# Decoder layer: relative-bias causal attention and 32-expert top-4 mixture of experts

A Trainium2 kernel in Tile, and a series of changes to it. Each change is traced through the code, then its result is given.

The kernel first runs attention over 256 rows: twelve steps project weight chunks that are split into a high and a low part, and interleave scores, softmax and transposes. A residual norm and a router follow, then a loop over 16 expert pairs gathers rows with one-hot matmuls, runs two matmul stages per expert and scatters the weighted result into `acc`. Weight chunks pass through 16 `wp` buffers and later three of `wp2`; `slot`, `done` and `prefetch` count entries in code order while Tile assigns the real slots and every semaphore. The last pair's scatter is left until after `more_blocks`, a runtime loop over blocks for experts with more than 64 rows. TensorE does the matmuls, ScalarE and VectorE evacuate PSUM and do most of the elementwise work, and the Sync and GpSimd queues carry the DMAs.

## The inputs

The reference program's inputs, by name, type and shape:

~~~text
x: float32 [1, 256, 1024]
rel_bias: float32 [32, 8]
a_w_in: float32 [1, 1024, 3072]
a_w_out: float32 [1, 1024, 1024]
b_w_in: float32 [0, 1024, 4096]
b_ln_g: float32 [0, 2048]
b_ln_b: float32 [0, 2048]
b_w_s: float32 [0, 8, 128, 128]
b_b_s: float32 [0, 8, 128]
b_w_out: float32 [0, 2048, 1024]
c_w_in: float32 [0, 1024, 3088]
c_w_gk_up: float32 [0, 16, 512]
c_b_gk: float32 [0, 512]
c_norm_g: float32 [0, 256]
c_w_out: float32 [0, 1024, 1024]
ln_g: float32 [1, 2, 1024]
ln_b: float32 [1, 2, 1024]
moe_w_router: float32 [1, 1024, 32]
moe_b_router: float32 [1, 32]
moe_w_gate_up: float32 [1, 32, 1024, 2048]
moe_b_gate_up: float32 [1, 32, 2048]
moe_w_down: float32 [1, 32, 1024, 1024]
moe_b_down: float32 [1, 32, 1024]
~~~

## The kernel

This version passes the check below.

~~~python
import itertools
import math
from contextlib import ExitStack
import numpy as np
import concourse.bass as bass
import concourse.tile as tile
from concourse import mybir
from concourse._compat import with_exitstack
F32 = mybir.dt.float32
FR = mybir.dt.float32r
BF = mybir.dt.bfloat16
I32 = mybir.dt.int32
U32 = mybir.dt.uint32
AF = mybir.ActivationFunctionType
OP = mybir.AluOpType
AX = mybir.AxisListType
PSUM = bass.MemoryType.PSUM
DRAM = bass.MemoryType.DRAM
S, D, H, DH = 256, 1024, 8, 128
NE, TOPK = 32, 4
KT = D // 128
CAP = 64
OFF = 1000.0
ALPHA = 2.0 ** 0.25
EPS = 1e-5
LIMIT = 7.0
SW_ALPHA = 1.702
NEG = -1.0e30
BUCKETS, MAX_DIST = 32, 128
W_SLOTS = 16
CONV = 4
C_ID, C_IOTA, C_E32, C_TRI, C_EV, C_CV, C_PM = 0, 128, 256, 288, 416, 512, 608
C_W = 609
def shape_consts():
    c = np.zeros((128, C_W), np.float32)
    c[:, C_ID:C_ID + 128] = np.eye(128)
    c[:, C_IOTA:C_IOTA + 128] = np.arange(128) % CAP - OFF
    c[:, C_E32:C_E32 + 32] = np.arange(32)
    c[:, C_TRI:C_TRI + 128] = np.triu(np.ones((128, 128)), 1)
    c[:, C_EV:C_EV + 96] = np.tile(np.arange(32), 3)
    c[:, C_CV:C_CV + 96] = np.repeat(CAP * np.arange(1, 4), 32)
    c[:, C_PM] = np.arange(128) % 32
    rel = np.arange(256)
    half = BUCKETS // 2
    nf = np.maximum(rel, 1).astype(np.float32)
    large = half + (np.log(nf / np.float32(half)) / np.float32(math.log(MAX_DIST / half))
                    * np.float32(BUCKETS - half)).astype(np.int32)
    bucket = np.where(rel < half, rel, np.minimum(large, BUCKETS - 1))
    onehot = (np.arange(BUCKETS)[:, None] == bucket[None, :]).astype(np.float32)
    return c, onehot
@with_exitstack
def tile_decoder_layer(ctx: ExitStack, tc, a, out):
    nc = tc.nc
    ctx.enter_context(tc.manual_schedule())
    cst = ctx.enter_context(tc.tile_pool(name="cst", bufs=1))
    wp = ctx.enter_context(tc.tile_pool(name="wp", bufs=W_SLOTS))
    dr = ctx.enter_context(tc.tile_pool(name="dr", bufs=1, space=DRAM))
    def small(name, w, p=128, dt=F32):
        return cst.tile([p, w], dt, name=name)
    c = small("c", C_W)
    h = cst.tile([128, 2, D], F32, name="h")
    posm = cst.tile([128, 2, NE], F32, name="posm")
    gates = cst.tile([128, 2, NE], F32, name="gates")
    om = small("om", 96)
    n_i = small("n_i", 1, dt=I32)
    bgu = cst.tile([96, 4, 512], BF, name="bgu")
    sel = small("sel", 32, p=96, dt=BF)
    ones = small("ones", 128)
    eps = small("eps", 1)
    ident = c[:, C_ID:C_ID + 128]
    iotam = c[:, C_IOTA:C_IOTA + 128]
    e32 = c[:, C_E32:C_E32 + 32]
    tri = c[:, C_TRI:C_TRI + 128]
    slots = [[wp, W_SLOTS, 0]]
    w_tiles = {}
    def slot(name, dt=F32):
        entry = next(v for v in reversed(slots) if v[2] < v[1])
        entry[2] += 1
        return entry[0].tile([128, 2048], dt, name=name, tag="w"), entry
    def free_slots():
        return sum(v[1] - v[2] for v in slots)
    def source(key):
        kind, e, k = key
        if kind == "in":
            return a["w_in"][e, :, k * 4:(k + 1) * 4, :]
        if kind == "out":
            return a["w_out"][k * 256:(k + 1) * 256, :].rearrange("(k p) c -> p k c", k=2)
        if kind == "gu":
            return a["w_gu"][e, k * 128:(k + 1) * 128, :].rearrange("(o p) c -> p o c", o=1)
        return a["w_dn"][e, k * 256:(k + 1) * 256, :].rearrange("(k p) c -> p k c", k=2)
    ORDER = [0, 2, 1, 3, 4, 5]
    todo = [("in", b, i) for b in ORDER for i in range(2)] + [("out", 0, j) for j in range(4)]
    for e in range(NE):
        todo += [("gu", e, k) for k in range(KT)] + [("dn", e, j) for j in range(4)]
    todo.reverse()
    reserve = [CONV]
    def fetch():
        key = todo.pop()
        src = source(key)
        t, entry = slot("w")
        nc.sync.dma_start(t.rearrange("p (k c) -> p k c", k=src.shape[1]), src)
        w_tiles[key] = t, entry
    def prefetch():
        while todo and free_slots() > reserve[0]:
            fetch()
    def take(key):
        return w_tiles[key][0]
    def done(key):
        _, entry = w_tiles.pop(key)
        entry[2] -= 1
        prefetch()
    def split(key, hi_engine, pieces=2, between=None):
        w = take(key)
        (hi, e_hi), (lo, e_lo) = slot("whi", FR), slot("wlo", FR)
        n = 2048 // pieces
        for i in range(pieces):
            s = slice(i * n, (i + 1) * n)
            hi_engine(hi[:, s], w[:, s])
            nc.vector.tensor_tensor(lo[:, s], w[:, s], hi[:, s].bitcast(F32), op=OP.subtract)
            if between:
                between(i)
        w_tiles["hi", key], w_tiles["lo", key] = (hi, e_hi), (lo, e_lo)
        done(key)
    def done_split(key):
        done(("hi", key))
        done(("lo", key))
    def act_copy(o, i):
        nc.scalar.copy(o, i)
    HALVES = (slice(0, 512), slice(512, 1024))
    class Stats:
        def __init__(self, pool, tag):
            self.st = pool.tile([128, 2, 6], F32, name=f"st_{tag}")
            self.t = pool.tile([128, 8], F32, name=f"rs_{tag}")
            self.mean, self.var, self.sd, self.v, self.u, self.rstd = (self.t[:, i:i + 1] for i in range(6))
        def add(self, i, r):
            nc.vector.bn_stats(self.st[:, i], r)
        def root(self):
            nc.vector.bn_aggr(self.t[:, 0:2], self.st.rearrange("p a b -> p (a b)"))
            nc.scalar.activation(self.sd, self.var, AF.Sqrt, bias=eps)
            nc.vector.tensor_scalar(self.v, self.var, EPS, None, op0=OP.add)
        def finish(self):
            y, u = self.rstd, self.u
            nc.vector.reciprocal(y, self.sd)
            nc.vector.scalar_tensor_tensor(u, y, y, self.v, op0=OP.mult, op1=OP.mult)
            nc.vector.tensor_scalar(u, u, -0.5, 1.5, op0=OP.mult, op1=OP.add)
            nc.vector.tensor_scalar(y, y, u, None, op0=OP.mult)
        def normal(self, r):
            nc.vector.tensor_scalar(r, r, self.mean, self.rstd, op0=OP.subtract, op1=OP.mult)
    hctx = ExitStack()
    hp = hctx.enter_context(tc.tile_pool(name="hp", bufs=1))
    pacc = hctx.enter_context(tc.tile_pool(name="pacc", bufs=4, space=PSUM))
    psc = hctx.enter_context(tc.tile_pool(name="psc", bufs=2, space=PSUM))
    p1 = hctx.enter_context(tc.tile_pool(name="p1", bufs=1, space=PSUM))
    xh = hp.tile([128, KT, S], FR, name="xh")
    xl = hp.tile([128, KT, S], FR, name="xl")
    BT = hp.tile([128, H, S], F32, name="BT")
    QT = hp.tile([128, H, S], F32, name="QT")
    KTt = hp.tile([128, H, S], F32, name="KTt")
    V = hp.tile([128, 2, D], F32, name="V")
    rb = hp.tile([32, H], F32, name="rb")
    oh = hp.tile([32, 256], F32, name="oh")
    rrow = hp.tile([H, 383], F32, name="rrow")
    wr = hp.tile([128, KT, NE], F32, name="wr")
    gb1T = hp.tile([128, 2 * KT], F32, name="gb1T")
    br = hp.tile([128, NE], F32, name="br")
    hT = KTt
    x = BT.rearrange("p h s -> p (h s)").rearrange("p (t d) -> p t d", t=2)
    gb1 = QT.rearrange("p h s -> p (h s)").rearrange("p (g d) -> p g d", g=2)
    oh_, ol_ = xh, xl
    xT, xT_entry = slot("xT")
    xT3 = xT.rearrange("p (k s) -> p k s", k=KT)
    nc.sync.dma_start(rb, a["rel_bias"])
    nc.sync.dma_start(oh, a["onehot"])
    key0 = todo.pop()
    w0, w0_entry = slot("w")
    w_tiles[key0] = w0, w0_entry
    w03 = w0.rearrange("p (k c) -> p k c", k=4)
    nc.sync.dma_start(xT3[:, 0:2], a["xT"][:, 0:2])
    for i in range(4):
        nc.sync.dma_start(w03[:, i:i + 1], source(key0)[:, i:i + 1])
        if i == 1:
            nc.sync.dma_start(xT3[:, 2:4], a["xT"][:, 2:4])
    nc.sync.dma_start(xT3[:, 4:8], a["xT"][:, 4:8])
    for _ in range(3):
        fetch()
    nc.vector.memset(eps, EPS)
    nc.vector.memset(ones, 1.0)
    nc.vector.memset(rrow[:, 0:127], NEG)
    rd = dr.tile([H, 383], F32, name="rd")
    def rel_bias():
        pr = p1.tile([128, 512], F32, name="p_tp")
        nc.tensor.matmul(pr[:H, :256], rb, oh, start=True, stop=True)
        nc.vector.tensor_copy(rrow[:, 127:383], pr[:H, :256])
        nc.sync.dma_start(rd, rrow)
        nc.sync.dma_start(BT, bass.AP(tensor=rd.tensor, offset=rd.offset,
                                      ap=[[1, 128], [383, H], [1, S]]))
    rel_bias()
    nc.sync.dma_start(c, a["consts"])
    bg, bg_entry = slot("bg")
    for i in range(3):
        nc.sync.dma_start(bg[32 * i:32 * i + 32], a["b_gu"])
    prefetch()
    def split_x(s):
        xhf, xlf = (t.rearrange("p k s -> p (k s)") for t in (xh, xl))
        nc.vector.tensor_copy(xhf[:, s], xT[:, s])
        nc.vector.tensor_tensor(xlf[:, s], xT[:, s], xhf[:, s].bitcast(F32), op=OP.subtract)
    split_x(slice(0, 512))
    split(key0, act_copy, 4, lambda i: split_x(slice(512, 1024)) if i == 1 else None)
    split_x(slice(1024, 2048))
    xT_entry[2] -= 1
    split(("in", ORDER[0], 1), act_copy)
    nc.gpsimd.dma_start(wr, a["w_r"].rearrange("(k p) e -> p k e", p=128))
    nc.gpsimd.dma_start(gb1T, a["ln1_T"])
    nc.gpsimd.dma_start(br, a["b_r"].to_broadcast([128, NE]))
    def split_bias(q):
        b = bg[:96, q * 512:(q + 1) * 512]
        bh = hp.tile([96, 512], BF, name="bh")
        for i in range(3):
            rows = slice(32 * i, 32 * i + 32)
            nc.scalar.copy(bgu[rows, q], b[rows])
            if i < 2:
                nc.scalar.copy(bh, b)
                nc.vector.tensor_tensor(b, b, bh, op=OP.subtract)
    chunks = [("in", b, i) for b in ORDER for i in range(2)] + [("out", 0, j) for j in range(4)]
    ahead = {k: n for k, n in zip(chunks, chunks[1:])}
    split_done = set(chunks[:2])
    def split_next(key):
        n = ahead.get(key)
        if n and n not in split_done:
            split_done.add(n)
            split(n, act_copy)
    def parts(key, k):
        return tuple(take((p, key)).rearrange("p (k c) -> p k c", k=k) for p in ("hi", "lo"))
    open_ps = {}
    def proj_qk(blk, i):
        key = ("in", blk, i)
        if i == 0:
            open_ps[blk] = [pacc.tile([128, 512], F32, name="acc") for _ in range(4)]
        ps = open_ps[blk]
        wh, wl = parts(key, 4)
        for k in range(4):
            for j in range(4):
                js = slice(j * 128, (j + 1) * 128)
                kk = i * 4 + k
                o = ps[j][:, :S]
                nc.tensor.matmul(o, wh[:, k, js], xh[:, kk, :], start=kk == 0, stop=False)
                nc.tensor.matmul(o, wh[:, k, js], xl[:, kk, :], start=False, stop=False)
                nc.tensor.matmul(o, wl[:, k, js], xh[:, kk, :], start=False, stop=kk == KT - 1)
        done_split(key)
    def evac(blk, dst):
        ps = open_ps[blk]
        if blk < 4:
            h0 = (blk % 2) * 4
            for j in range(4):
                (nc.scalar.copy if j % 2 else nc.vector.tensor_copy)(dst[:, h0 + j, :], ps[j][:, :S])
        else:
            c0 = (blk % 2) * 512
            nc.scalar.copy(V[:, 0, c0:c0 + 512], ps[0])
            nc.vector.tensor_copy(V[:, 1, c0:c0 + 512], ps[1])
    def proj_v(blk, i):
        key = ("in", blk, i)
        if i == 0:
            open_ps[blk] = [pacc.tile([128, 512], F32, name="acc") for _ in range(2)]
        ps = open_ps[blk]
        wh, wl = parts(key, 4)
        for k in range(4):
            for t in range(2):
                ts = slice(t * 128, (t + 1) * 128)
                kk = i * 4 + k
                nc.tensor.matmul(ps[t], xh[:, kk, ts], wh[:, k, :], start=kk == 0, stop=False)
                nc.tensor.matmul(ps[t], xh[:, kk, ts], wl[:, k, :], start=False, stop=False)
                nc.tensor.matmul(ps[t], xl[:, kk, ts], wh[:, k, :], start=False, stop=kk == KT - 1)
        done_split(key)
    P = {}
    SC = DH ** -0.5
    SPANS = ((0, 128), (128, 384))
    def scores(hh):
        ps = psc.tile([128, 512], F32, name="sc")
        nc.tensor.matmul(ps[:, 0:128], QT[:, hh, 0:128], KTt[:, hh, 0:128], start=True, stop=True)
        nc.tensor.matmul(ps[:, 128:384], QT[:, hh, 128:256], KTt[:, hh, :], start=True, stop=True)
        P[hh] = ps
    def softmax(hh):
        ps = P[hh]
        p = hp.tile([128, 384], F32, name="p", bufs=4)
        st = hp.tile([128, 8], F32, name="sst", bufs=4)
        for t, (lo, hi) in enumerate(SPANS):
            nc.vector.scalar_tensor_tensor(p[:, lo:hi], ps[:, lo:hi], SC, BT[:, hh, :hi - lo][:, ::-1],
                                           op0=OP.mult, op1=OP.add)
        for t, (lo, hi) in enumerate(SPANS):
            nc.vector.tensor_reduce(st[:, t:t + 1], p[:, lo:hi], axis=AX.X, op=OP.max, negate=True)
        for t, (lo, hi) in enumerate(SPANS):
            nc.scalar.activation(p[:, lo:hi], p[:, lo:hi], AF.Exp, bias=st[:, t:t + 1],
                                 accum_out=st[:, 2 + t:3 + t])
        P[hh] = p, st
    def softmax_norm(hh):
        p, st = P[hh]
        nc.vector.reciprocal(st[:, 4:6], st[:, 2:4])
        for t, (lo, hi) in enumerate(SPANS):
            nc.vector.tensor_scalar(p[:, lo:hi], p[:, lo:hi], st[:, 4 + t:5 + t], None, op0=OP.mult)
    def p_transpose(hh):
        p, st = P.pop(hh)
        ps = p1.tile([128, 512], F32, name="p_tp")
        for i in range(3):
            s = slice(i * 128, (i + 1) * 128)
            nc.tensor.transpose(ps[:, s], p[:, s], ident)
        nc.scalar.copy(QT[:, hh, :], ps[:, :256])
        nc.scalar.copy(KTt[:, hh, :128], ps[:, 256:384])
    def pv(hh):
        ps = psc.tile([128, 512], F32, name="sc")
        d0 = hh * 128
        nc.tensor.matmul(ps[:, 0:256], V[:, 0, d0:d0 + 128], QT[:, hh, :], start=True, stop=False)
        nc.tensor.matmul(ps[:, 128:256], V[:, 1, d0:d0 + 128], KTt[:, hh, :128], start=False, stop=True)
        nc.scalar.copy(oh_[:, hh, :], ps[:, 0:256])
        nc.vector.tensor_tensor(ol_[:, hh, :], ps[:, 0:256], oh_[:, hh, :].bitcast(F32), op=OP.subtract)
    score_at = {4: [0], 5: [1], 6: [2], 7: [3], 8: [4, 5], 9: [6], 10: [7]}
    trans_at = {6: [0], 7: [1], 8: [2], 9: [3], 10: [4, 5], 11: [6, 7]}
    for n in range(12):
        blk, i = ORDER[n // 2], n % 2
        last = n == 11
        split_next(("in", blk, i))
        if 1 <= n <= 4:
            split_bias(n - 1)
        if n == 4:
            bg_entry[2] -= 1
        for hh in score_at.get(n - 1, []):
            softmax(hh)
        (proj_qk if blk < 4 else proj_v)(blk, i)
        if last:
            for hh in score_at.get(n - 1, []):
                softmax_norm(hh)
        if i == 1:
            evac(blk, QT if blk < 2 else KTt)
        if not last:
            for hh in score_at.get(n - 1, []):
                softmax_norm(hh)
        for hh in score_at.get(n, []):
            scores(hh)
        for hh in trans_at.get(n, []):
            p_transpose(hh)
    nc.gpsimd.dma_start(x, a["x"].rearrange("(t p) d -> p t d", p=128))
    nc.vector.tensor_scalar(sel, e32[:96], c[:96, C_PM:C_PM + 1], None, op0=OP.is_equal)
    for hh in range(8):
        pv(hh)
        if hh == 3:
            split_next(("out", 0, 0))
    nc.gpsimd.dma_start(gb1[:, 0, :], a["ln_g"][0:1, :].to_broadcast([128, D]))
    nc.gpsimd.dma_start(gb1[:, 1, :], a["ln_b"][0:1, :].to_broadcast([128, D]))
    r = [V[:, t, :] for t in range(2)]
    M = small("M", 2 * NE).rearrange("p (t e) -> p t e", t=2)
    lg = small("lg", 2 * NE).rearrange("p (t e) -> p t e", t=2)
    m8 = small("m8", 16).rearrange("p (t e) -> p t e", t=2)
    nc.scalar.preload_act_table(AF.Sqrt)
    stats = [Stats(hp, f"a{t}") for t in range(2)]
    o_ps = [[pacc.tile([128, 512], F32, name="acc") for _ in range(2)] for _ in range(2)]
    def out_part(j, t, cbs):
        wo = parts(("out", 0, j), 2)
        ts = slice(t * 128, (t + 1) * 128)
        for q in range(2):
            hh = 2 * j + q
            wh, wl = (w[:, q] for w in wo)
            for cb in cbs:
                nc.tensor.matmul(o_ps[t][cb], oh_[:, hh, ts], wh[:, HALVES[cb]], start=hh == 0, stop=False)
                nc.tensor.matmul(o_ps[t][cb], oh_[:, hh, ts], wl[:, HALVES[cb]], start=False, stop=False)
            for cb in cbs:
                nc.tensor.matmul(o_ps[t][cb], ol_[:, hh, ts], wh[:, HALVES[cb]], start=False, stop=hh == H - 1)
    def residual(t, cb):
        rc = r[t][:, HALVES[cb]]
        nc.vector.scalar_tensor_tensor(rc, x[:, t, HALVES[cb]], ALPHA, o_ps[t][cb], op0=OP.mult, op1=OP.add)
        stats[t].add(cb, rc)
    def norm_T(t):
        for q in range(2):
            pt = psc.tile([128, 512], F32, name="sc")
            for k in range(4):
                kk = q * 4 + k
                nc.tensor.transpose(pt[:, k * 128:(k + 1) * 128], r[t][:, kk * 128:(kk + 1) * 128], ident)
            for k in range(4):
                kk = q * 4 + k
                o, i = hT[:, kk, t * 128:(t + 1) * 128], pt[:, k * 128:(k + 1) * 128]
                g, b = gb1T[:, kk:kk + 1], gb1T[:, KT + kk:KT + kk + 1]
                if t == 1 and k % 2:
                    nc.vector.tensor_scalar(o, i, g, b, op0=OP.mult, op1=OP.add)
                else:
                    nc.scalar.activation(o, i, AF.Identity, scale=g, bias=b)
    def gain_shift(t, eng):
        eng.tensor_tensor(h[:, t], r[t], gb1[:, 0], op=OP.mult)
        eng.tensor_tensor(h[:, t], h[:, t], gb1[:, 1], op=OP.add)
    for j in range(2):
        split_next(("out", 0, j))
        if j == 1:
            split_next(("out", 0, 2))
            reserve[0] = 0
        for t in range(2):
            out_part(j, t, (0, 1))
        done_split(("out", 0, j))
    out_part(2, 0, (0, 1))
    out_part(3, 0, (0,))
    residual(0, 0)
    out_part(3, 0, (1,))
    residual(0, 1)
    stats[0].root()
    stats[0].finish()
    stats[0].normal(r[0])
    out_part(2, 1, (0, 1))
    done_split(("out", 0, 2))
    out_part(3, 1, (0,))
    residual(1, 0)
    norm_T(0)
    gain_shift(0, nc.gpsimd)
    out_part(3, 1, (1,))
    done_split(("out", 0, 3))
    residual(1, 1)
    stats[1].root()
    stats[1].finish()
    stats[1].normal(r[1])
    def route(t):
        pl = p1.tile([128, 512], F32, name="ov")
        for k in range(KT):
            nc.tensor.matmul(pl[:, :NE], hT[:, k, t * 128:(t + 1) * 128], wr[:, k, :],
                             start=k == 0, stop=k == KT - 1)
        nc.vector.tensor_tensor(lg[:, t], pl[:, :NE], br, op=OP.add)
        i8 = small(f"i8{t}", 8, dt=U32)
        nc.vector.max(m8[:, t], lg[:, t])
        nc.vector.max_index(i8, m8[:, t], lg[:, t])
        i8f = small(f"i8f{t}", 8)
        nc.vector.tensor_copy(i8f, i8)
        eq = hp.tile([128, TOPK, NE], F32, name="eq")
        nc.vector.tensor_tensor(eq, e32[:, None, :].to_broadcast([128, TOPK, NE]),
                                i8f[:, 0:TOPK, None].to_broadcast([128, TOPK, NE]), op=OP.is_equal)
        nc.vector.tensor_reduce(M[:, t], eq.rearrange("p k e -> p e k"), axis=AX.X, op=OP.add)
        pp = p1.tile([128, 512], F32, name="p_tp")
        if t == 1:
            nc.tensor.matmul(pp[:, :NE], ones, M[:, 0], start=True, stop=False)
        nc.tensor.matmul(pp[:, :NE], tri, M[:, t], start=t == 0, stop=True)
        nc.vector.scalar_tensor_tensor(posm[:, t], M[:, t], -OFF, pp[:, :NE], op0=OP.mult, op1=OP.add)
    def gate_weights(t):
        E = small(f"E{t}", NE)
        zs = small(f"zs{t}", 4)
        nc.vector.tensor_scalar(zs[:, 0:1], m8[:, t, 0:1], -1.0, None, op0=OP.mult)
        nc.scalar.activation(E, lg[:, t], AF.Exp, bias=zs[:, 0:1])
        nc.vector.scalar_tensor_tensor(E, E, 1.0, M[:, t], op0=OP.mult, op1=OP.mult,
                                       accum_out=zs[:, 1:2])
        nc.vector.reciprocal(zs[:, 2:3], zs[:, 1:2])
        nc.vector.tensor_scalar(gates[:, t], E, zs[:, 2:3], None, op0=OP.mult)
    route(0)
    norm_T(1)
    gain_shift(1, nc.vector)
    route(1)
    hctx.close()
    wp2 = ctx.enter_context(tc.tile_pool(name="wp2", bufs=3, reuse_waits="tile"))
    mp = ctx.enter_context(tc.tile_pool(name="mp", bufs=1, reuse_waits="tile"))
    pm = ctx.enter_context(tc.tile_pool(name="pm", bufs=1, space=PSUM, reuse_waits="tile"))
    slots.append([wp2, 3, 0])
    acc = mp.tile([128, 2, D], F32, name="accu")
    bd, bd_entry = slot("bd")
    bdn, gT = bd[:NE, :D], bd[:NE, D:D + S]
    nc.gpsimd.dma_start(bdn, a["b_dn"])
    prefetch()
    def tp_tile():
        return pm.tile([128, 512], F32, name="tp", bufs=3)
    def pair_onehots(e):
        shape = [128, 2, 2, CAP]
        OH = mp.tile(shape, F32, name="OH")
        io = iotam[:, None, :].rearrange("p o (s c) -> p o s c", s=2).to_broadcast(shape)
        po = posm[:, :, e:e + 2][:, :, :, None].to_broadcast(shape)
        nc.vector.tensor_tensor(OH, io, po, op=OP.is_equal)
        return OH
    def pair_gates(e, OH):
        Gd = mp.tile([128, 2, 2, 2, CAP], F32, name="Gd")
        for s in range(2):
            gb = gates[:, :, e + s:e + s + 1].to_broadcast([128, 2, CAP])
            for cb in range(2):
                nc.vector.tensor_tensor(Gd[:, cb, :, s ^ cb, :], OH[:, :, s, :], gb, op=OP.mult)
        return Gd
    def pair_gather(OH):
        xg = mp.tile([128, KT, 2 * CAP], F32, name="xg")
        def quarter(q):
            ps = tp_tile()
            for k in range(4):
                kk = q * 4 + k
                for t in range(2):
                    nc.tensor.matmul(ps[:, k * 128:(k + 1) * 128], h[:, t, kk * 128:(kk + 1) * 128],
                                     OH[:, t].rearrange("p s c -> p (s c)"), start=t == 0, stop=t == 1)
            nc.scalar.copy(xg[:, q * 4:q * 4 + 4, :], ps.rearrange("p (k c) -> p k c", k=4))
        return xg, quarter
    def stage1(xg, chunk, onehot_e, after):
        hgu = [pm.tile([128, 512], F32, name=n) for n in ("hg", "hu")]
        for i in range(2):
            for s in range(2):
                nc.tensor.matmul(hgu[i][s * 64:(s + 1) * 64], onehot_e, bgu[:, 2 * i + s, :],
                                 start=True, stop=False)
        for k in range(KT):
            w = chunk(k)
            for i in range(2):
                for s in range(2):
                    q = 2 * i + s
                    nc.tensor.matmul(hgu[i][s * 64:(s + 1) * 64], xg(k), w[:, q * 512:(q + 1) * 512],
                                     start=False, stop=k == KT - 1)
            after(k)
        return hgu
    def swiglu(hgu):
        g7 = mp.tile([128, 512], F32, name="g7")
        sg = mp.tile([128, 512], F32, name="sg")
        u7 = mp.tile([128, 512], F32, name="u7")
        nc.vector.tensor_scalar(g7, hgu[0], LIMIT, None, op0=OP.min)
        nc.scalar.activation(sg, g7, AF.Sigmoid, scale=SW_ALPHA)
        nc.vector.tensor_scalar(u7, hgu[1], LIMIT, -LIMIT, op0=OP.min, op1=OP.max)
        nc.vector.tensor_tensor(g7, g7, sg, op=OP.mult)
        nc.vector.scalar_tensor_tensor(u7, u7, 1.0, g7, op0=OP.add, op1=OP.mult)
        return u7
    def act_T(act):
        ps = tp_tile()
        for j in range(4):
            nc.tensor.transpose(ps[:, j * 128:(j + 1) * 128], act[:, j * 128:(j + 1) * 128], ident)
        aT = mp.tile([128, 4, 2, CAP], F32, name="aT")
        nc.scalar.copy(aT, ps.rearrange("p (j s c) -> p j s c", j=4, s=2))
        return aT
    def stage2(aT, chunk, swap, Y, after):
        y_ps = pm.tile([128, 512], F32, name="yp")
        for j in range(4):
            w = chunk(j).rearrange("p (k c) -> p k c", k=2)
            for k in range(2):
                kk = 2 * j + k
                for s in range(2):
                    nc.tensor.matmul(y_ps[s * 64:(s + 1) * 64], aT[:, kk % 4, kk // 4, :],
                                     w[:, k, HALVES[s ^ swap]], start=kk == 0, stop=kk == KT - 1)
            after(j)
        for s in range(2):
            nc.scalar.copy(Y[s * 64:(s + 1) * 64, s ^ swap, :], y_ps[s * 64:(s + 1) * 64])
    def pair_slots_T(Gd, GT=None):
        ps = tp_tile()
        for cb in range(2):
            for t in range(2):
                i = 2 * cb + t
                nc.tensor.transpose(ps[:, i * 128:(i + 1) * 128],
                                    Gd[:, cb, t].rearrange("p s c -> p (s c)"), ident)
        if GT is None:
            GT = mp.tile([128, 2, 2, 128], F32, name="GT")
        nc.scalar.copy(GT, ps.rearrange("p (b t c) -> p b t c", b=2, t=2))
        return GT
    def add_acc(t, cb, po):
        d = acc[:, t, HALVES[cb]]
        nc.vector.tensor_tensor(d, po, d, op=OP.add)
    def pair_scatter(GT, Y, t):
        for cb in range(2):
            po = pm.tile([128, 512], F32, name="o", bufs=2)
            nc.tensor.matmul(po, GT[:, cb, t, :], Y[:, cb, :], start=True, stop=True)
            add_acc(t, cb, po)
    def start_acc():
        ps = tp_tile()
        for t in range(2):
            nc.tensor.transpose(ps[:NE, t * 128:(t + 1) * 128], gates[:, t], ident)
        nc.scalar.copy(gT, ps[:NE, :256])
        for t in range(2):
            for cs in HALVES:
                po = pm.tile([128, 512], F32, name="o", bufs=2)
                nc.tensor.matmul(po, gT[:, t * 128:(t + 1) * 128], bdn[:, cs], start=True, stop=True)
                nc.vector.scalar_tensor_tensor(acc[:, t, cs], h[:, t, cs], ALPHA, po,
                                               op0=OP.mult, op1=OP.add)
    def overflow_list():
        cn = tp_tile()
        for t in range(2):
            nc.tensor.matmul(cn[:, :NE], ones, M[:, t], start=t == 0, stop=t == 1)
        cnt = small("cnt", NE)
        nc.scalar.copy(cnt, cn[:, :NE])
        fl = small("fl", 96)
        one96 = small("one96", 96)
        nc.vector.memset(one96, 1.0)
        nc.vector.tensor_tensor(fl.rearrange("p (k e) -> p k e", k=3),
                                cnt[:, None, :].to_broadcast([128, 3, NE]),
                                c[:, C_CV:C_CV + 96].rearrange("p (k e) -> p k e", k=3), op=OP.is_gt)
        nc.vector.tensor_tensor_scan(om, one96, fl, 0.0, op0=OP.mult, op1=OP.add)
        nc.vector.tensor_copy(n_i, om[:, 95:96])
        nc.vector.tensor_tensor(om, om, fl, op=OP.mult)
    def y_tile():
        return mp.tile([128, 2, 512], F32, name="Y", bufs=2)
    def spread_gain():
        row, gb2 = slot("row")[0], slot("gb2")[0]
        nc.sync.dma_start(row[0:1, :D], a["ln_g"][1:2, :])
        nc.sync.dma_start(row[0:1, D:], a["ln_b"][1:2, :])
        for i in range(4):
            ps = tp_tile()
            s = slice(i * 512, (i + 1) * 512)
            nc.tensor.matmul(ps, ones[0:1, :], row[0:1, s], start=True, stop=True)
            nc.scalar.copy(gb2[:, s], ps)
        return gb2
    def more_blocks():
        bufs = itertools.cycle([slot("lw")[0] for _ in range(4)])
        spare = slot("spare")[0]
        Y2 = spare[:, :1024].rearrange("p (b c) -> p b c", b=2)
        GT2 = spare[:, 1024:1536].rearrange("p (b t c) -> p b t c", b=2, t=2)
        itn = small("itn", 1)
        nc.vector.memset(itn, 1.0)
        n_reg = nc.values_load(n_i[0:1, 0:1], min_val=0, max_val=15,
                               skip_runtime_bounds_check_because="1024 choices fill at most 15 further blocks")
        with tc.For_i(0, n_reg, 1):
            ev = mp.tile([128, 96], F32, name="ev")
            ec = mp.tile([128, 2], F32, name="ec")
            for i, col in enumerate((C_EV, C_CV)):
                nc.vector.scalar_tensor_tensor(ev, om, itn, c[:, col:col + 96], op0=OP.is_equal, op1=OP.mult,
                                               accum_out=ec[:, i:i + 1])
            nc.vector.tensor_scalar(itn, itn, 1.0, None, op0=OP.add)
            ei = mp.tile([128, 1], I32, name="ei")
            nc.vector.tensor_copy(ei, ec[:, 0:1])
            e_reg = nc.values_load(ei[0:1, 0:1], engines=[mybir.EngineType.SP], min_val=0, max_val=NE - 1,
                                   skip_runtime_bounds_check_because="a sum of one expert's number at most")
            one_e = mp.tile([128, NE], F32, name="one_e")
            nc.vector.tensor_scalar(one_e, e32, ec[:, 0:1], None, op0=OP.is_equal)
            pg = mp.tile([128, 4], F32, name="pg")
            scr = mp.tile([128, NE], F32, name="scr")
            for t in range(2):
                nc.vector.scalar_tensor_tensor(scr, posm[:, t], 1.0, one_e, op0=OP.mult, op1=OP.mult,
                                               accum_out=pg[:, t:t + 1])
                nc.vector.scalar_tensor_tensor(scr, gates[:, t], 1.0, one_e, op0=OP.mult, op1=OP.mult,
                                               accum_out=pg[:, 2 + t:3 + t])
            nc.vector.tensor_scalar(pg[:, 0:2], pg[:, 0:2], ec[:, 1:2], None, op0=OP.subtract)
            sel_e = mp.tile([96, 1], BF, name="sel_e")
            nc.vector.tensor_scalar(sel_e, c[:96, C_PM:C_PM + 1], ec[:96, 0:1], None, op0=OP.is_equal)
            OH = mp.tile([128, 2, 2, CAP], F32, name="OH")
            Gd = mp.tile([128, 2, 2, 2, CAP], F32, name="Gd")
            for t in range(2):
                for s in range(2):
                    nc.vector.tensor_scalar(OH[:, t, s], iotam[:, :CAP], pg[:, t:t + 1], None, op0=OP.is_equal)
                    for cb in range(2):
                        nc.vector.tensor_scalar(Gd[:, cb, t, s], iotam[:, :CAP], pg[:, t:t + 1], pg[:, 2 + t:3 + t],
                                                op0=OP.is_equal, op1=OP.mult)
            xg, quarter = pair_gather(OH)
            quarter(0)
            quarter(1)
            def load(key_src, k):
                t = next(bufs)
                nc.sync.dma_start(t.rearrange("p (k c) -> p k c", k=k), key_src)
                return t
            def gu_chunk(k):
                return load(a["w_gu"][bass.ds(e_reg, 1), k * 128:(k + 1) * 128, :].rearrange("o p c -> p o c"), 1)
            def dn_chunk(j):
                return load(a["w_dn"][bass.ds(e_reg, 1), j * 256:(j + 1) * 256, :]
                            .rearrange("o (k p) c -> p (o k) c", k=2), 2)
            hgu = stage1(lambda k: xg[:, k, :CAP], gu_chunk, sel_e.to_broadcast([96, CAP]), lambda k: None)
            act = swiglu(hgu)
            GT = pair_slots_T(Gd, GT2)
            aT = act_T(act)
            stage2(aT, dn_chunk, 0, Y2, lambda j: None)
            for t in range(2):
                for cb in range(2):
                    po = pm.tile([128, 512], F32, name="o", bufs=2)
                    q = slice(cb * 64, (cb + 1) * 64)
                    nc.tensor.matmul(po, GT[q, cb, t, :], Y2[q, cb, :], start=True, stop=True)
                    add_acc(t, cb, po)
    OH = pair_onehots(0)
    xg, quarter = pair_gather(OH)
    quarter(0)
    quarter(1)
    for t in range(2):
        gate_weights(t)
    nc.scalar.preload_act_table(AF.Sigmoid)
    Gd = pair_gates(0, OH)
    GT = Y = None
    for p in range(NE // 2):
        ahead_pair = p + 1 < NE // 2
        Y_old, Y = Y, y_tile()
        for s in range(2):
            e = 2 * p + s
            hgu = stage1(lambda k: xg[:, k, s * CAP:(s + 1) * CAP], lambda k: take(("gu", e, k)),
                         sel[:, e:e + 1].to_broadcast([96, CAP]), lambda k: done(("gu", e, k)))
            if s and ahead_pair:
                OH = pair_onehots(e + 1)
            act = swiglu(hgu)
            if GT is not None:
                pair_scatter(GT, Y_old, s)
            elif p == 0:
                (overflow_list if s else start_acc)()
                if s:
                    bd_entry[2] -= 1
                    prefetch()
            if s and ahead_pair:
                xg, quarter = pair_gather(OH)
                quarter(0)
            aT = act_T(act)
            if s:
                GT = pair_slots_T(Gd)
                if ahead_pair:
                    quarter(1)
                    Gd = pair_gates(e + 1, OH)
            if e == NE - 2:
                gb2 = spread_gain()
            stage2(aT, lambda j: take(("dn", e, j)), s, Y, lambda j: done(("dn", e, j)))
    more_blocks()
    nc.scalar.preload_act_table(AF.Sqrt)
    stats = [Stats(mp, f"b{t}") for t in range(2)]
    for t in range(2):
        for cb in range(2):
            po = pm.tile([128, 512], F32, name="o", bufs=2)
            nc.tensor.matmul(po, GT[:, cb, t, :], Y[:, cb, :], start=True, stop=True)
            add_acc(t, cb, po)
            stats[t].add(cb, acc[:, t, HALVES[cb]])
        stats[t].root()
    for t, eng in enumerate((nc.gpsimd, nc.vector)):
        stats[t].finish()
        stats[t].normal(acc[:, t])
        for s in HALVES:
            o = h[:, t, s]
            eng.tensor_tensor(o, acc[:, t, s], gb2[:, :D][:, s], op=OP.mult)
            eng.tensor_tensor(o, o, gb2[:, D:][:, s], op=OP.add)
            nc.sync.dma_start(out[t * 128:(t + 1) * 128, s], o)
def kernel(**inputs):
    import concourse.bacc as bacc
    from concourse.bass_utils import run_bass_kernel_spmd
    def arr(name):
        return np.asarray(inputs[name])
    x = arr("x")[0]
    consts, onehot = shape_consts()
    w_in = arr("a_w_in")[0].reshape(KT, 128, 6, 512).transpose(2, 1, 0, 3)
    arrays = {
        "x": x,
        "xT": x.T.reshape(KT, 128, S).transpose(1, 0, 2),
        "rel_bias": arr("rel_bias"),
        "w_in": w_in,
        "w_out": arr("a_w_out")[0],
        "ln_g": arr("ln_g")[0],
        "ln_b": arr("ln_b")[0],
        "ln1_T": np.concatenate([arr(n)[0, 0].reshape(KT, 128).T for n in ("ln_g", "ln_b")], axis=1),
        "w_r": arr("moe_w_router")[0],
        "b_r": arr("moe_b_router"),
        "w_gu": arr("moe_w_gate_up")[0],
        "b_gu": arr("moe_b_gate_up")[0],
        "w_dn": arr("moe_w_down")[0],
        "b_dn": arr("moe_b_down")[0],
        "consts": consts,
        "onehot": onehot,
    }
    arrays = {f"in_{k}": np.ascontiguousarray(v) for k, v in arrays.items()}
    nc = bacc.Bacc("TRN2", target_bir_lowering=False, num_devices=1)
    aps = {k[3:]: nc.dram_tensor(k, v.shape, mybir.dt.from_np(v.dtype), kind="ExternalInput").ap()
           for k, v in arrays.items()}
    out = nc.dram_tensor("out_0", (S, D), F32, kind="ExternalOutput").ap()
    with tile.TileContext(nc) as tc:
        tile_decoder_layer(tc, aps, out)
    res = run_bass_kernel_spmd(nc, [arrays], core_ids=[0])
    return res.results[0]["out_0"].reshape(1, S, D)
~~~

## The check

Each version is built for the chip and then run in the instruction-level simulator with its race detector on. The run must end, and the outputs must be finite and agree with the reference within bounds. A version can fail by a data race (a PSUM bank conflict among them), a semaphore race, a deadlock, NaN or inf, wrong values, a read of memory that it has not written, or a refusal by the build. The simulator fills memory that was never written with NaN and refuses most reads of bytes that still belong to an earlier tile. Tile gives a tile its slot at its first write; tiles of one tag take their slots in the order in which the code first writes them, while other ready work may be reordered; a deadlock over slots is found when the kernel is built.

## Change 1, to the kernel above

~~~diff
--- before.py
+++ after.py
@@ -637,9 +637,9 @@
                             .rearrange("o (k p) c -> p (o k) c", k=2), 2)
             hgu = stage1(lambda k: xg[:, k, :CAP], gu_chunk, sel_e.to_broadcast([96, CAP]), lambda k: None)
             act = swiglu(hgu)
-            GT = pair_slots_T(Gd, GT2)
+            GT = pair_slots_T(Gd)
             aT = act_T(act)
-            stage2(aT, dn_chunk, 0, Y2, lambda j: None)
+            stage2(aT, dn_chunk, 0, Y, lambda j: None)
             for t in range(2):
                 for cb in range(2):
                     po = pm.tile([128, 512], F32, name="o", bufs=2)
~~~

Inside the loop of `more_blocks`, the transposed gates now go to a new `GT` tile from `mp` and the expert output to the pair loop's `Y`, where `GT2` and `Y2` in `spare` were used. Two things are to be checked: whether the single `GT` slot of `mp` is free when the loop writes its tile, and whether `Y` holds the last pair's rows when the final scatter reads it.

`GT` of `mp` has one buffer. Within the pair loop that is enough: both `pair_scatter(GT, Y_old, s)` calls of a pair stand before its `GT = pair_slots_T(Gd)`. The sixteenth pair's tile is read elsewhere, by the four `nc.tensor.matmul(po, GT[:, cb, t, :], Y[:, cb, :], start=True, stop=True)` after `more_blocks()`.

Without `GT2`, `pair_slots_T` makes another `GT` tile inside the runtime loop. One slot, one holder: its copy needs the old tile released, and the release needs those four matmuls. They cannot come forward, because their `po` tiles have the tag `o`, first written in code order, behind the loop's four `o` tiles. The loop's four come from matmuls that read the new `GT`. The circle is closed, so the build finds no order.

`Y` needs no new slot, but `stage2` overwrites expert 30's rows in it before the final scatter, and the loop's matmul still reads `Y2[q, cb, :]`, which nothing writes. The overwriting of `Y` is a fault of execution; slots are assigned in the build, which stops first.

Verdict: it deadlocks.

Result: the version deadlocked.

~~~text
DeadlockException: Deadlock detected!
Tile GT_5278 (needed by I-5151, BassTileLoopBlock from kernel.py::595) is waiting for a slot of tag 'GT' (without tag= or offset=, a tile's tag is its name) of pool 'mp' (bufs=1); all of that tag's slots are held by GT_5116.
If the tiles on a line above must be live at the same time, raise bufs= for their tag or give some of them another tag.
  line 736, in kernel: with tile.TileContext(nc) as tc:
~~~

## Change 2, to the kernel above

~~~diff
--- before.py
+++ after.py
@@ -196,9 +196,6 @@
                                       ap=[[1, 128], [383, H], [1, S]]))
     rel_bias()
     nc.sync.dma_start(c, a["consts"])
-    bg, bg_entry = slot("bg")
-    for i in range(3):
-        nc.sync.dma_start(bg[32 * i:32 * i + 32], a["b_gu"])
     prefetch()
     def split_x(s):
         xhf, xlf = (t.rearrange("p k s -> p (k s)") for t in (xh, xl))
@@ -213,14 +210,16 @@
     nc.gpsimd.dma_start(gb1T, a["ln1_T"])
     nc.gpsimd.dma_start(br, a["b_r"].to_broadcast([128, NE]))
     def split_bias(q):
-        b = bg[:96, q * 512:(q + 1) * 512]
+        bg = hp.tile([96, 512], F32, name="bg")
         bh = hp.tile([96, 512], BF, name="bh")
         for i in range(3):
+            nc.gpsimd.dma_start(bg[32 * i:32 * i + 32], a["b_gu"][:, q * 512:(q + 1) * 512])
+        for i in range(3):
             rows = slice(32 * i, 32 * i + 32)
-            nc.scalar.copy(bgu[rows, q], b[rows])
+            nc.scalar.copy(bgu[rows, q], bg[rows])
             if i < 2:
-                nc.scalar.copy(bh, b)
-                nc.vector.tensor_tensor(b, b, bh, op=OP.subtract)
+                nc.scalar.copy(bh, bg)
+                nc.vector.tensor_tensor(bg, bg, bh, op=OP.subtract)
     chunks = [("in", b, i) for b in ORDER for i in range(2)] + [("out", 0, j) for j in range(4)]
     ahead = {k: n for k, n in zip(chunks, chunks[1:])}
     split_done = set(chunks[:2])
@@ -320,8 +319,6 @@
         split_next(("in", blk, i))
         if 1 <= n <= 4:
             split_bias(n - 1)
-        if n == 4:
-            bg_entry[2] -= 1
         for hh in score_at.get(n - 1, []):
             softmax(hh)
         (proj_qk if blk < 4 else proj_v)(blk, i)
~~~

The bias `b_gu` is no longer held whole in a `wp` slot; `split_bias` loads each 512-column quarter into a `[96, 512]` `hp` tile `bg` through the GpSimd queue. Two things are to be checked: whether `hp` with `bg` fits in SBUF beside `wp` and `cst`, and whether each quarter's load into the one `bg` buffer follows the last read of the quarter before.

`wp` takes 16 × 8,192 = 131,072 bytes of a partition and `cst`, each tile rounded up to 32 bytes, 18,240. `hp` holds six tiles of 8,192 bytes (`xh`, `xl`, `BT`, `QT`, `KTt`, `V`), four `p` buffers of 1,536 and 5,664 bytes of smaller tiles, together 60,960. `bg` adds 2,048. The sum is 212,320. The Trainium skill's page "SBUF — State Buffer" gives 224 KiB less a 16 KiB descriptor scratch, about 208 KiB, so the pools fit.

`split_bias` runs at steps 1 to 4 and makes one `bg` tile per call. Its first accesses are the three GpSimd loads; its last is `nc.scalar.copy(bgu[rows, q], bg[rows])` at `i` = 2, after two subtractions. Tile releases a tile after all its accessors, and there is one buffer, so the next quarter's first load waits for that copy. A quarter's copies and subtractions need its own loads, each other and the one `bh` buffer, which the quarter before gives up after its second subtraction; in front of the bias loads the GpSimd queue has only the loads of `wr`, `gb1T` and `br`. No circle forms.

Verdict: it passes the check.

Result: the version passed the check.

## Change 3, to the kernel above

~~~diff
--- before.py
+++ after.py
@@ -67,6 +67,7 @@
     sel = small("sel", 32, p=96, dt=BF)
     ones = small("ones", 128)
     eps = small("eps", 1)
+    gbT = small("gbT", 4 * KT)
     ident = c[:, C_ID:C_ID + 128]
     iotam = c[:, C_IOTA:C_IOTA + 128]
     e32 = c[:, C_E32:C_E32 + 32]
@@ -161,7 +162,6 @@
     oh = hp.tile([32, 256], F32, name="oh")
     rrow = hp.tile([H, 383], F32, name="rrow")
     wr = hp.tile([128, KT, NE], F32, name="wr")
-    gb1T = hp.tile([128, 2 * KT], F32, name="gb1T")
     br = hp.tile([128, NE], F32, name="br")
     hT = KTt
     x = BT.rearrange("p h s -> p (h s)").rearrange("p (t d) -> p t d", t=2)
@@ -210,7 +210,7 @@
     xT_entry[2] -= 1
     split(("in", ORDER[0], 1), act_copy)
     nc.gpsimd.dma_start(wr, a["w_r"].rearrange("(k p) e -> p k e", p=128))
-    nc.gpsimd.dma_start(gb1T, a["ln1_T"])
+    nc.gpsimd.dma_start(gbT, a["ln_T"])
     nc.gpsimd.dma_start(br, a["b_r"].to_broadcast([128, NE]))
     def split_bias(q):
         b = bg[:96, q * 512:(q + 1) * 512]
@@ -318,9 +318,9 @@
         blk, i = ORDER[n // 2], n % 2
         last = n == 11
         split_next(("in", blk, i))
-        if 1 <= n <= 4:
-            split_bias(n - 1)
-        if n == 4:
+        if 4 <= n <= 7:
+            split_bias(n - 4)
+        if n == 7:
             bg_entry[2] -= 1
         for hh in score_at.get(n - 1, []):
             softmax(hh)
@@ -376,7 +376,7 @@
             for k in range(4):
                 kk = q * 4 + k
                 o, i = hT[:, kk, t * 128:(t + 1) * 128], pt[:, k * 128:(k + 1) * 128]
-                g, b = gb1T[:, kk:kk + 1], gb1T[:, KT + kk:KT + kk + 1]
+                g, b = gbT[:, kk:kk + 1], gbT[:, KT + kk:KT + kk + 1]
                 if t == 1 and k % 2:
                     nc.vector.tensor_scalar(o, i, g, b, op0=OP.mult, op1=OP.add)
                 else:
@@ -574,14 +574,15 @@
     def y_tile():
         return mp.tile([128, 2, 512], F32, name="Y", bufs=2)
     def spread_gain():
-        row, gb2 = slot("row")[0], slot("gb2")[0]
-        nc.sync.dma_start(row[0:1, :D], a["ln_g"][1:2, :])
-        nc.sync.dma_start(row[0:1, D:], a["ln_b"][1:2, :])
+        gb2 = slot("gb2")[0]
         for i in range(4):
             ps = tp_tile()
-            s = slice(i * 512, (i + 1) * 512)
-            nc.tensor.matmul(ps, ones[0:1, :], row[0:1, s], start=True, stop=True)
-            nc.scalar.copy(gb2[:, s], ps)
+            for k in range(4):
+                kk = 4 * i + k
+                dg = mp.tile([128, 128], F32, name="dg", bufs=2)
+                nc.vector.tensor_scalar(dg, ident, gbT[:, 2 * KT + kk:2 * KT + kk + 1], None, op0=OP.mult)
+                nc.tensor.matmul(ps[:, k * 128:(k + 1) * 128], ones, dg, start=True, stop=True)
+            nc.scalar.copy(gb2[:, i * 512:(i + 1) * 512], ps)
         return gb2
     def more_blocks():
         bufs = itertools.cycle([slot("lw")[0] for _ in range(4)])
@@ -718,7 +719,8 @@
         "w_out": arr("a_w_out")[0],
         "ln_g": arr("ln_g")[0],
         "ln_b": arr("ln_b")[0],
-        "ln1_T": np.concatenate([arr(n)[0, 0].reshape(KT, 128).T for n in ("ln_g", "ln_b")], axis=1),
+        "ln_T": np.concatenate([arr(n)[0, i].reshape(KT, 128).T for i in range(2) for n in ("ln_g", "ln_b")],
+                               axis=1),
         "w_r": arr("moe_w_router")[0],
         "b_r": arr("moe_b_router"),
         "w_gu": arr("moe_w_gate_up")[0],
~~~

Both layer norms' gains and shifts are loaded transposed into `gbT`, `spread_gain` builds `gb2` from diagonal tiles `dg` multiplied by `ones`, and `split_bias` runs at steps 4 to 7. Two things are to be checked: whether the four `start=True` matmuls per `ps` bank give `gb2` the `ln_T` values in column order, and whether `slot` finds free entries while `bg` is held through step 7.

`ln_T` is four blocks of eight columns: first gain, first shift, second gain, second shift. `norm_T` reads columns 0 to 15, and `2 * KT + kk` reaches 16 to 31. `dg` holds one such column on its diagonal, so `ones` times `dg` puts `gbT[c, 16 + kk]` in column `c` of every row: element `kk * 128 + c` of gain, then shift. The four matmuls of a `ps` write disjoint 128-column ranges, each a complete group. By the Trainium skill's page "PSUM — Partial Sum Buffer", a starting matmul clears the bank's written-bits and not its data; nothing accumulates afterwards, so all 512 columns survive for the copy.

`prefetch` keeps `CONV` = 4 of 16 entries free, and `bg` is among the 12 in use. From step 1 each `split` raises 12 to 14, its `done` gives 13, `done_split` 11, and `prefetch` refills to 12. The peak is 14 through step 7. In `spread_gain` 16 of 19 entries hold chunks, and only `gb2` is requested.

Verdict: it passes the check.

Result: the version passed the check.

## Change 4, to the kernel above

~~~diff
--- before.py
+++ after.py
@@ -627,7 +627,7 @@
             quarter(0)
             quarter(1)
             def load(key_src, k):
-                t = next(bufs)
+                t = wp.tile([128, 2048], F32, name="w")
                 nc.sync.dma_start(t.rearrange("p (k c) -> p k c", k=k), key_src)
                 return t
             def gu_chunk(k):
@@ -637,9 +637,9 @@
                             .rearrange("o (k p) c -> p (o k) c", k=2), 2)
             hgu = stage1(lambda k: xg[:, k, :CAP], gu_chunk, sel_e.to_broadcast([96, CAP]), lambda k: None)
             act = swiglu(hgu)
-            GT = pair_slots_T(Gd, GT2)
+            GT = pair_slots_T(Gd)
             aT = act_T(act)
-            stage2(aT, dn_chunk, 0, Y2, lambda j: None)
+            stage2(aT, dn_chunk, 0, Y, lambda j: None)
             for t in range(2):
                 for cb in range(2):
                     po = pm.tile([128, 512], F32, name="o", bufs=2)
~~~

In `more_blocks`, `load` takes a new `wp` tile named `w` for each chunk instead of cycling `bufs`, and the loop uses a new `GT` tile and the pair loop's `Y`. Two things are to be checked: whether each tile of `load` gets a `wp` slot while `gb2` stays live, and whether the last pair's `GT` and `Y` remain intact until the final scatter reads them.

`wp.tile([128, 2048], F32, name="w")` has no tag, so its tag is its name, `w`, the one `slot` uses: 16 slots. A trip makes 8 `gu_chunk` and 4 `dn_chunk` tiles, 12 in all. By then every expert chunk and `row` have had their last read, and the tiles behind `bufs` and `spare` are never written, so they hold no slot. `gb2` holds one at most. At least 15 slots serve 12 tiles, so this place holds.

`GT` of `mp` has one buffer, held by the sixteenth pair's tile until the four scatter matmuls after `more_blocks()` have read it. The loop's `pair_slots_T(Gd)` now writes a second `GT` tile, which needs that release. Those matmuls write `o` tiles, which follow the loop's four `o` tiles in code order, and the loop's four read the new `GT`. Each waits for the other, so the build cannot place the loop.

`Y` would also be damaged: `stage2` writes over expert 30's rows, while the loop's scatter reads the unwritten `Y2`. The overwriting of `Y` needs execution, which the build never reaches.

Verdict: it deadlocks.

Result: the version deadlocked.

~~~text
DeadlockException: Deadlock detected!
Tile GT_5286 (needed by I-5151, BassTileLoopBlock from kernel.py::595) is waiting for a slot of tag 'GT' (without tag= or offset=, a tile's tag is its name) of pool 'mp' (bufs=1); all of that tag's slots are held by GT_5116.
If the tiles on a line above must be live at the same time, raise bufs= for their tag or give some of them another tag.
  line 736, in kernel: with tile.TileContext(nc) as tc:
~~~

## Change 5, to the kernel above

~~~diff
--- before.py
+++ after.py
@@ -669,9 +669,6 @@
                 pair_scatter(GT, Y_old, s)
             elif p == 0:
                 (overflow_list if s else start_acc)()
-                if s:
-                    bd_entry[2] -= 1
-                    prefetch()
             if s and ahead_pair:
                 xg, quarter = pair_gather(OH)
                 quarter(0)
~~~

The release of `bd_entry` and the `prefetch` call after `overflow_list` are removed, so the entry that `bd` took stays counted as used to the end. Two things are to be checked: whether `slot` still finds a free entry for every tile of `spread_gain` and `more_blocks`, and whether the `prefetch` calls in `done` alone fetch every chunk in `todo` before its `take`.

`wp` and `wp2` count 16 + 3 = 19 entries, and `bd` keeps one. `spread_gain` runs at `e == NE - 2`, after all eight `gu` chunks of expert 30 are done. Four `dn` chunks of expert 30 and twelve chunks of expert 31 remain: 16, with `bd` 17. `row` and `gb2` take the eighteenth and nineteenth entries. The sixteen chunks are done before `more_blocks`, which starts from 3 entries and adds four `lw` and one `spare`, making 8.

`reserve[0]` is 0 by then, and every `in` and `out` entry has been returned, so the `prefetch` after `slot("bd")` brings the chunks held to 18: twelve chunks of expert 0 and six of expert 1. `todo` yields chunks in the order in which `stage1` and `stage2` take them. Each `done` frees one entry and its `prefetch` fetches the next chunk, so 18 stay fetched until `todo` is empty, after 384 − 18 = 366 calls. That is expert 30's sixth `gu`; the next two free exactly the entries for `row` and `gb2`. Every `take` finds its key.

Verdict: it passes the check.

Result: the version passed the check.
